# Two-layer forward pass: LRU, gated attention, retention and feed-forward

A Trainium2 kernel in Tile, and a series of changes to it. Each change is traced through the code, then its result is given.

The kernel keeps the activations as eight `[128, 512]` tiles and runs two layers of mixers and feed-forward blocks, with each large fp32 product formed by three `float32r` matmuls in `mm3`. Python generators emit the instructions: `main` walks the weight tiles in a fixed order, and spawned chains evacuate PSUM and run the gates, scans and norms on VectorE, ScalarE and GpSimd. `Flow` decides when a chain emits, from modelled costs, while the conditions that chains yield, such as `has(...)` and `Slots.take`, say what must already have been emitted. In `hg_chain` the decay products are built level by level into `qa`, `ka` and `sta`, and then two `k_o` banks accumulate the outputs. Tags such as `qp`, `f`, `k`, `st` and `lr_a` are reused inside one layer, so a later tile waits for the earlier holder's readers.

## The inputs

The reference program's inputs, by name, type and shape:

~~~text
x: float32 [1, 512, 1024]
norm1_w: float32 [2, 1024]
w_in: float32 [2, 1024, 3072]
lru_conv_w: float32 [2, 4, 512]
lru_conv_b: float32 [2, 512]
lru_wa: float32 [2, 8, 64, 64]
lru_ba: float32 [2, 512]
lru_wx: float32 [2, 8, 64, 64]
lru_bx: float32 [2, 512]
lru_lambda: float32 [2, 512]
ret_norm_w: float32 [2, 256]
hg_lower_bounds: float32 [2, 256]
hg_norm_w: float32 [2, 256]
w_out: float32 [2, 1024, 1024]
norm2_w: float32 [2, 1024]
ffn_w_up: float32 [2, 1024, 5632]
ffn_conv_w: float32 [2, 3, 5632]
ffn_conv_b: float32 [2, 5632]
ffn_w_down: float32 [2, 2816, 1024]
final_norm_w: float32 [1024]
~~~

## The kernel

This version passes the check below. Parts that the changes do not touch are left out, as marked.

~~~python
from contextlib import ExitStack
import concourse.bass as bass
import concourse.tile as tile
from concourse import mybir
from concourse._compat import with_exitstack
F32 = mybir.dt.float32
F32R = mybir.dt.float32r
U8 = mybir.dt.uint8
I32 = mybir.dt.int32
AF = mybir.ActivationFunctionType
ALU = mybir.AluOpType
PSUM = bass.MemoryType.PSUM
S = 512
D = 1024
DEPTH = 2
KD = D // 128
NC = S // 128
NU = 22
GROUPS = [6, 6, 6, 4]
LEVELS = [1, 2, 4, 8, 16, 32, 64]
EPS = 1e-6
NRAW = 3
NMM = 4
NEV = 4
HOP = 0.18
FIRST = ["x0", 0, "x1", 1, "x2", "x3", 2, "x4", "x5", 3, "x6", "x7"]
WARM = 9
LATE = 2
GT = (1, 4, 6)
PCOLS = {}
# ... lines 31 to 37 left out
PL = _o
CCOLS = {}
# ... lines 40 to 46 left out
CW = _o
MW = CCOLS["mask"][1] + 128
CSMALL = CCOLS["cos"][0]
WCOL = {"lx": 0, "lg": 512, "hg": 2816, "rg": 1792}
TAIL = "lx0 lx1 lx2 lx3 hg0 hg1 rg0 rg1 lg0 lg1 lg2 lg3".split()
TAIL = [(t[:2], int(t[2])) for t in TAIL]
WIN = (
# ... lines 54 to 57 left out
WNAMES = (
# ... lines 59 to 62 left out
YORDER = [6, 7, 4, 5, 0, 1, 2, 3]
class Flow:
    def __init__(self):
        self.now = 0.0
        self.mark = 0.0
        self.last = None
        self.free = {}
        self.dma = 0.0
        self.chains = []
        self.count = 0
    def spawn(self, gen, delay=0.0):
        self.chains.append([self.now + delay, self.count, None, gen])
        self.count += 1
    def later(self, delay, fn):
        def gen():
            fn()
            return
            yield
        self.spawn(gen(), delay)
    def op(self, eng, cost):
        t = max(self.mark if eng != self.last else self.now, self.free.get(eng, 0.0)) + cost
        if eng == self.last:
            t += 0.12
        self.free[eng] = t
        self.last = eng
        self.mark = max(self.mark, t + HOP)
    def pe(self, cost):
        self.now += cost
        self.mark = max(self.mark, self.now + HOP)
    def load(self, nbytes):
        self.dma = max(self.dma, self.now + 1.6) + nbytes / 358e3
        return self.dma + 0.3
# ... lines 95 to 112 left out
    def advance(self):
        t = [c[0] for c in self.chains if c[0] > self.now]
        assert t, "nothing to wait for"
        self.now = min(t)
    def run(self, main):
        for w in main:
            self.step()
            if callable(w):
                while not w():
                    self.advance()
                    self.step()
            self.mark, self.last = self.now, None
        while self.chains:
            self.step()
            if self.chains:
                self.advance()
class Timed:
    TABLE = {"Sigmoid": "s", "Exp": "e", "Tanh": "e", "Ln": "n", "Sqrt": "q", "Gelu_apprx_tanh": "g", "Silu": "l"}
    def __init__(self, flow, name, eng):
        self.flow, self.name, self.eng, self.table = flow, name, eng, None
# ... lines 133 to 153 left out
    def __init__(self, n):
        self.n = n
    def free(self):
        return self.n > 0
    def take(self):
        if not self.n:
            yield self.free
        while not self.n:
            yield self.free
        self.n -= 1
    def give(self):
        self.n += 1
@with_exitstack
def kernel_body(ctx, tc, x_in, win, wout, wup, wdn, lruw, params, consts, out):
    nc = tc.nc
    low = ctx.enter_context(tc.tile_pool(name="low", bufs=1, reuse_waits="tile"))
    const = ctx.enter_context(tc.tile_pool(name="const", bufs=1))
    low.tile([128, 896], F32, name="spare")
    xpool = ctx.enter_context(tc.tile_pool(name="xp", bufs=1))
    xwpool = ctx.enter_context(tc.tile_pool(name="xwp", bufs=1))
    rpool = ctx.enter_context(tc.tile_pool(name="rp", bufs=1))
    rawp = ctx.enter_context(tc.tile_pool(name="raw", bufs=NRAW))
    wp = ctx.enter_context(tc.tile_pool(name="wp", bufs=4))
    mm_ps = ctx.enter_context(tc.tile_pool(name="mm", bufs=NMM, space=PSUM))
    sm_ps = ctx.enter_context(tc.tile_pool(name="sm", bufs=8 - NMM, space=PSUM))
    ctx.enter_context(tc.manual_schedule())
    fl = Flow()
    T = nc.tensor
    V, A, G = Timed(fl, "V", nc.vector), Timed(fl, "A", nc.scalar), Timed(fl, "G", nc.gpsimd)
# ... lines 183 to 185 left out
    prm = const.tile([128, DEPTH * PL + 8], F32, name="prm")
    csm = const.tile([128, CSMALL], F32, name="csm")
    cbig = const.tile([128, 2 * S], F32, name="cbig")
    msk = const.tile([128, len(LEVELS) - 1, 32], U8, name="msk")
    lamc = const.tile([128, DEPTH, 4, 3], F32, name="lamc")
    lbc = const.tile([128, DEPTH, 2, 2], F32, name="lbc")
    const.tile([128, 32], F32, name="pad")
    rpool.tile([128, 32], F32, name="pad")
    hmean = const.tile([128, 128], F32R, name="hmean")
    ones = const.tile([128, 128], F32R, name="ones")
    eps = const.tile([128, 1], F32, name="eps")
    x = [xpool.tile([128, S], F32, name=f"x{k}") for k in range(KD)]
    def cc(name):
        o, w = CCOLS[name]
        return csm[:, o:o + w] if o < CSMALL else cbig[:, o - CSMALL:o - CSMALL + w]
    ident, tri, kin, kout, g128 = cc("ident"), cc("tri"), cc("kin"), cc("kout"), cc("g128")
    hind, hm2, dmean, id64 = cc("hind"), cc("hm2"), cc("dmean"), cc("id64")
    gtab = [cc("G0"), cc("G1")]
    def pc(l, name, j=0, n=1):
        o = l * PL + PCOLS[name] + j
        return prm[:, o:o + n]
    starts = [sum(GROUPS[:i]) for i in range(len(GROUPS))]
    UPS = [[t for u in range(starts[g], starts[g] + GROUPS[g]) for t in (u, u + NU)] for g in range(len(GROUPS))]
    FFN = [("u", 0), ("u", 1), ("d", 0), ("u", 2), ("d", 1), ("u", 3), ("d", 2), ("d", 3)]
# ... lines 210 to 220 left out
    NW = len(wlist)
    HELD = NW - KD
    raws, etas, ready = {}, {}, {}
    pos = {"raw": 0, "prep": 0, "use": 0}
    def fetch():
        i = pos["raw"]
        if i < NW:
            pos["raw"] += 1
            w = wlist[i].shape[1]
            etas[i] = fl.load(128 * 4 * w)
            raws[i] = rawp.tile([128, 1024], F32, name="raw")
            nc.sync.dma_start(out=raws[i][:, 0:w], in_=wlist[i])
    def prep():
        i = pos["prep"]
        pos["prep"] += 1
        return split_w(i)
    def split_w(i):
# ... lines 238 to 243 left out
        if i >= HELD:
            wh = xwpool.tile([128, S], F32R, name=f"xh{i - HELD}")
            wl = xwpool.tile([128, S], F32R, name=f"xl{i - HELD}")
        else:
            wh = wp.tile([128, 1024], F32R, name="wh")
            wl = wp.tile([128, 1024], F32R, name="wl")
        A.activation(out=wh[:, 0:w], in_=raw[:, 0:w], func=AF.Copy)
        yield None
        V.tensor_tensor(out=wl[:, 0:w], in0=raw[:, 0:w], in1=wh[:, 0:w].bitcast(F32), op=ALU.subtract)
        fetch()
        ready[i] = (wh, wl)
    def next_w(ahead=2):
        i = pos["use"]
        pos["use"] += 1
        while pos["prep"] < NW and pos["prep"] <= i + ahead and (pos["prep"] < HELD or i >= HELD - 2):
            fl.spawn(prep())
            fl.step()
        if i not in ready:
            yield lambda: i in ready
        return ready.pop(i)
    def mm3(ps, ah, al, bh, bl, start, stop, cost=0.68):
        T.matmul(out=ps, lhsT=ah, rhs=bh, start=start, stop=False)
        T.matmul(out=ps, lhsT=ah, rhs=bl, start=False, stop=False)
        T.matmul(out=ps, lhsT=al, rhs=bh, start=False, stop=stop)
        fl.pe(cost)
    def small(cost, **kw):
        T.matmul(**kw)
        fl.pe(cost)
    def psum(shape, name):
        yield from sm.take()
        return sm_ps.tile(shape, F32, name=name, tag="sm")
    def drop(slots):
        fl.later(fl.mark - fl.now, slots.give)
    def rsqrt_cols(pool, ps, shape, name, bufs=1, out=None):
        v = pool.tile(shape, F32, name=f"{name}_v", bufs=bufs)
        r = pool.tile(shape, F32, name=f"{name}_rc", bufs=bufs)
        t = pool.tile(shape, F32, name=f"{name}_nt", bufs=bufs)
# ... lines 281 to 316 left out
    def new_norm(nw, pool):
        n = Norm()
        n.pool = pool
        n.nw, n.h, n.lo, n.sq, n.rb = nw, {}, {}, 0, None
        n.ssq = None
        n.fast = n.wide = False
        return n
    def split_x(n, k):
        h = n.pool.tile([128, S], F32R, name=f"xh{k}", bufs=1)
        lo = n.pool.tile([128, S], F32R, name=f"xl{k}", bufs=1)
        A.activation(out=h, in_=x[k], func=AF.Copy, scale=n.nw(k))
        yield None
        V.scalar_tensor_tensor(out=lo, in0=x[k], scalar=n.nw(k), in1=h.bitcast(F32),
                               op0=ALU.mult, op1=ALU.subtract)
        n.h[k] = h
        yield None
        n.lo[k] = lo
    def square_x(n, k):
        if n.ssq is None:
            n.ssq = rpool.tile([128, S], F32, name="ssq")
            A.activation(out=n.ssq, in_=x[k], func=AF.Square)
            yield None
        else:
            sq = rpool.tile([128, S], F32, name="sq", bufs=3)
# ... lines 341 to 347 left out
    def finish_norm(n):
        if n.wide:
            v = rpool.tile([128, S], F32, name="rb")
            yield from rsqrt_wide(n.ssq, v, lambda t, i: rpool.tile([128, S], t, name="sq", bufs=3), ones, "rms_ps")
# ... lines 352 to 365 left out
        rb = rpool.tile([128, S], F32, name="rb")
# ... lines 367 to 370 left out
    def norm_tile(n, k):
        yield from split_x(n, k)
        yield from square_x(n, k)
    def setup_small():
        tp = rpool
        for l in range(DEPTH):
            lam = pc(l, "lam", 0, 4)
            ab = tp.tile([128, 4], F32, name="sp_ab")
            V.tensor_scalar(out=ab, in0=lam, scalar1=-1.0, scalar2=None, op0=ALU.mult)
            rl = tp.tile([128, 4], F32, name="sp_rl")
            V.tensor_scalar(out=rl, in0=ab, scalar1=0.0, scalar2=None, op0=ALU.max)
            V.tensor_tensor(out=ab, in0=ab, in1=lam, op=ALU.max)
            e = tp.tile([128, 4], F32, name="sp_e")
            A.activation(out=e, in_=ab, func=AF.Exp, scale=-1.0)
            yield None
            z = tp.tile([128, 4], F32, name="sp_z")
# ... lines 387 to 389 left out
            z2 = tp.tile([128, 4], F32, name="sp_z2")
            V.tensor_tensor(out=z2, in0=z, in1=z, op=ALU.mult)
            yield None
            s = tp.tile([128, 4], F32, name="sp_s")
# ... lines 394 to 403 left out
    def setup_lb():
        tp = rpool
        p0, p1 = pc(0, "lb", 0, 2), pc(1, "lb", 0, 2)
        mx = tp.tile([128, 2], F32, name="sm_m")
        V.tensor_tensor(out=mx, in0=p0, in1=p1, op=ALU.max)
        ex = tp.tile([128, 2, 2], F32, name="sm_e")
# ... lines 410 to 421 left out
    def matmul_tiles(n, count, done, first=False, freed=None, joint=False):
        i = 0
        while i < count:
            pair = 2 if first and i == 0 else 1
            got = []
            for p in range(pair):
                w = yield from next_w()
                yield from mm.take()
                ps = mm_ps.tile([128, S], F32, name="pps", tag="mm")
# ... lines 431 to 454 left out
    def mixers(l, n):
        ms = ExitStack()
        mp = ms.enter_context(tc.tile_pool(name=f"mix{l}", bufs=1, reuse_waits="tile"))
# ... lines 458 to 460 left out
        def has(key):
            return lambda: key in evt
        def evac(key):
            yield lambda: key in ps_of and n.rb is not None
            yield from ev.take()
            t = mp.tile([128, S], F32, name="ev", bufs=NEV)
            V.tensor_tensor(out=t, in0=ps_of.pop(key), in1=n.rb, op=ALU.mult)
            drop(mm)
            yield None
            return t
        def evac_v(key):
            yield lambda: key in ps_of and n.rb is not None
            v = mp.tile([128, NC, 256], F32, name="v", bufs=2)
            for b, ps in enumerate(ps_of.pop(key)):
                for i in range(2):
                    c = 2 * b + i
                    A.activation(out=v[:, c, :], in_=ps[:, i, :], func=AF.Copy, scale=n.rc[:, c:c + 1])
                drop(mm)
                yield None
            return v
        hns = Slots(1)
        def head_norm(src, on, key):
            yield from hns.take()
            sq = mp.tile([128, S], F32, name="lr_a", bufs=4)
            v = mp.tile([128, S], F32, name="lr_a", bufs=4)
            def tile_of(t, i):
                return mp.tile([128, S], t, name=("hn_h", "hn_l")[i])
            A.activation(out=sq, in_=src, func=AF.Square)
            yield None
            yield from rsqrt_wide(sq, v, tile_of, hmean, "hn_ps")
            V.scalar_tensor_tensor(out=src, in0=src, scalar=-0.5, in1=v, op0=ALU.mult, op1=ALU.mult)
            drop(hns)
            on[key] = src
            evt.add(("on", key))
        def head_norm_cols(src, on, key):
            yield from sqs.take()
            sq = mp.tile([128, S], F32, name="sq", bufs=2)
# ... lines 498 to 504 left out
            hx = low.tile([128, NC, 2, 64], F32, name="hc_x")
# ... lines 506 to 517 left out
        def split_y(src, k):
            i = YORDER.index(k)
            yield has(("xfree", i))
            h = xwpool.tile([128, S], F32R, name=f"xh{i}")
            lo = xwpool.tile([128, S], F32R, name=f"xl{i}")
            A.activation(out=h, in_=src, func=AF.Copy)
            yield None
            V.tensor_tensor(out=lo, in0=src, in1=h.bitcast(F32), op=ALU.subtract)
            yield None
            y[k] = (h, lo)
        def gated(key, on, okey, nw, k):
            g = yield from evac(key)
            yield from sqs.take()
            sg = mp.tile([128, S], F32, name="sq", bufs=2)
# ... lines 532 to 541 left out
        def key_rows(src, fill):
            ps = yield from psum([128, NC - 1, 128], "k_tps")
            for c in range(NC - 1):
                T.transpose(ps[:, c, :], src[:, c * 128:(c + 1) * 128], ident)
                fl.pe(0.11)
            yield None
            kr = mp.tile([128, NC - 1, 128], F32, name="k_rows", bufs=2)
            fill(kr, ps)
            drop(sm)
            yield None
            return kr
        def states(kr, v, ft, dec):
# ... lines 554 to 557 left out
            sv = low.tile([128, NC - 1, 128], F32, name="r_sv")
# ... lines 559 to 566 left out
            return sv
        def mix_values(ft, v, sc, sv, q):
            ops = yield from psum([128, S], "k_o")
            for c in range(1, NC):
# ... lines 571 to 581 left out
        hon, ron = {}, {}
        vv = {}
        qa = mp.tile([128, 2, 2 * S], F32, name="qp")
        fa = mp.tile([128, 2 * S], F32, name="f")
        ka = mp.tile([128, 2 * S], F32, name="k")
        sta = mp.tile([128, 4 * NC, 128], F32, name="st")
        NB = 2 * NC
        def hg_forget(ft):
            fp = yield from evac(("hf", ft))
            f, kt = fa[:, ft * S:ft * S + S], ka[:, ft * S:ft * S + S]
            lb, olb = lbc[:, l, ft, 0:1], lbc[:, l, ft, 1:2]
            A.activation(out=f, in_=fp, func=AF.Sigmoid)
            A.activation(out=kt, in_=fp, func=AF.Sigmoid, scale=-1.0)
            drop(ev)
            yield None
            V.tensor_scalar(out=f, in0=f, scalar1=olb, scalar2=lb, op0=ALU.mult, op1=ALU.add)
            V.tensor_scalar(out=kt, in0=kt, scalar1=olb, scalar2=None, op0=ALU.mult)
            yield None
            evt.add(("hfk", ft))
        def hg_values():
            vz = low.tile([128, NC, 2, 256], F32, name="vz")
            for b in range(2):
                G.memset(vz[64 - 64 * b:128 - 64 * b, :, b, :], 0.0)
            vv["h"] = v = yield from evac_v("hv")
            for b in range(2):
                bs = slice(64 * b, 64 * b + 64)
                A.activation(out=vz[bs, :, b, :], in_=v[bs], func=AF.Copy)
            vv["z"] = vz
            yield None
            evt.add("hv")
        def hg_query(ft):
            ts = slice(ft * S, ft * S + S)
            if ft == 0:
                for h in range(2):
                    G.memset(qa[64 - 64 * h:128 - 64 * h, h, :], 0.0)
                G.memset(sta[64:128, :, 64:128], 0.0)
            q = yield from evac(("hq", ft))
            yield from sqs.take()
            sg = mp.tile([128, S], F32, name="sq", bufs=2)
            A.activation(out=sg, in_=q, func=AF.Sigmoid)
            yield None
            V.tensor_tensor(out=q, in0=q, in1=sg, op=ALU.mult)
            yield has(("hfk", ft))
            yield None
            qk = sg
            V.tensor_tensor(out=qk, in0=q, in1=ka[:, ts], op=ALU.mult)
            V.tensor_tensor(out=q, in0=q, in1=fa[:, ts], op=ALU.mult)
            yield None
            for h in range(2):
                hs = slice(64 * h, 64 * h + 64)
                A.activation(out=qa[hs, h, ts], in_=q[hs, :], func=AF.Copy)
            drop(ev)
            dps = yield from psum([128, NC, 2], "hg_dps")
            for c in range(NC):
                small(0.21, out=dps[:, c, :], lhsT=qk[:, c * 128:(c + 1) * 128], rhs=hind)
            drop(sqs)
            yield None
            V.tensor_tensor(out=sta[:, ft * NB:ft * NB + NB, 0:64],
                            in0=dps.rearrange("p c h -> p (c h)").unsqueeze(2).to_broadcast([128, NB, 64]),
                            in1=id64.unsqueeze(1).to_broadcast([128, NB, 64]), op=ALU.mult)
            drop(sm)
            yield None
            evt.add(("hq", ft))
        def hg_chain():
# ... lines 646 to 648 left out
            for i, s in enumerate(LEVELS):
                if s == 64:
                    pl = yield from psum([128, NC, 2, 64], "hg_pl")
                else:
                    pl = yield from psum([128, NB, 2, 32], "hg_pl")
                for c in range(NB):
                    for b in range(1 if s == 64 else 2):
                        m = 64 * (c % 2) if s == 64 else 64 * b
                        q0 = c * 128 + 64 * b
                        n = 128 if s == 64 else 64
                        rhs = qa[:, :, q0:q0 + n].rearrange("p h (b t s) -> p h b t s", t=2, s=s)[:, :, :, 1, :]
                        small(0.13 if s == 64 else 0.07,
                              out=pl[m:m + 64, c // 2 if s == 64 else c].rearrange("p h (b s) -> p h b s", s=s),
                              lhsT=ka[:, q0:q0 + 64], rhs=rhs, skip_group_check=True)
                yield None
# ... lines 664 to 666 left out
                V.tensor_tensor(out=kl, in0=kl, in1=pv[:, :, 1:2].to_broadcast([128, nb2, s]), op=ALU.mult)
                qr = qa.rearrange("p h (b t s) -> p h b t s", t=2, s=s)[:, :, :, 1, :]
                V.tensor_tensor(out=qr, in0=qr,
                                in1=pv[:, :, 0].unsqueeze(1).unsqueeze(3).to_broadcast([128, 2, nb2, s]), op=ALU.mult)
                go = fl.mark
                p2 = mp.tile([128, S], F32, name="hg_p", bufs=2)
                V.tensor_tensor(out=p2[:, 0:nb2], in0=pv[:, :, 0], in1=pv[:, :, 1], op=ALU.mult)
                if s == 64:
                    for m in range(2):
                        A.activation(out=sta[0:64].rearrange("p (c m h) q -> p c m h q", m=2, h=2)[:, :, m, :, 64:128],
                                     in_=pl[64 * m:64 * m + 64], func=AF.Copy)
                elif s == 32:
                    for m in (0, 64):
                        A.activation(out=sta[m:m + 32, :, 32:64], in_=pl[m:m + 32].rearrange("p c h q -> p (c h) q"),
                                     func=AF.Copy)
                else:
                    V.copy_predicated(
                        out=sta[:, :, 0:64].rearrange("p g (b t s) -> p g b t s", t=2, s=s)[:, :, :, 1, :],
                        mask=msk[:, i, :].rearrange("p (b s) -> p b s", s=s).unsqueeze(1).to_broadcast(
                            [128, 2 * NB, 32 // s, s]),
                        data=pl.rearrange("p c h (b s) -> p (c h) b s", s=s),
                    )
                drop(sm)
                p = p2
                if s == 1:
                    evt.add("f_free")
                yield go - fl.now
            def fill(kr, ps):
                A.activation(out=kr, in_=ps, func=AF.Copy)
            krs = []
            for ft in range(2):
                krs.append((yield from key_rows(ka[:, ft * S:ft * S + S], fill)))
            yield has("hv")
            v, vz = vv["h"], vv["z"]
            ps = yield from psum([128, 2, NC - 1, 64], "k_mps")
            for ft in range(2):
                for c in range(NC - 1):
                    for h in range(2):
                        hs = slice(64 * h, 64 * h + 64)
                        d0 = (2 * ft + h) * 64
                        small(0.06, out=ps[hs, ft, c, :], lhsT=krs[ft][:, c, hs], rhs=v[:, c, d0:d0 + 64],
                              skip_group_check=True)
            yield None
            sv = mp.tile([128, 2, NC - 1, 64], F32, name="k_sv")
            V.tensor_copy(out=sv[:, :, 0, :], in_=ps[:, :, 0, :])
            for ft in range(2):
                for c in range(1, NC - 1):
                    V.scalar_tensor_tensor(out=sv[:, ft, c, :], in0=sv[:, ft, c - 1, :],
                                           scalar=p[:, ft * NC + c:ft * NC + c + 1], in1=ps[:, ft, c, :],
                                           op0=ALU.mult, op1=ALU.add)
            drop(sm)
            yield None
            pss = []
            for ft in range(2):
                pss.append((yield from psum([128, S], "k_o")))
            for ft in range(2):
                ops = pss[ft]
                for b in range(2):
                    for c in range(NC):
                        for h in range(2):
                            d0 = (2 * ft + h) * 64
                            small(0.12, out=ops[64 * h:64 * h + 64, c * 128 + 64 * b:(c + 1) * 128],
                                  lhsT=vz[:, c, b, d0:d0 + 64], rhs=sta[:, ft * NB + 2 * c + h, 0:128 - 64 * b],
                                  start=b == c == 0, stop=False, skip_group_check=True)
                for c in range(1, NC):
                    for h in range(2):
                        small(0.11, out=ops[64 * h:64 * h + 64, c * 128:(c + 1) * 128], lhsT=sv[:, ft, c - 1, :],
                              rhs=qa[:, h, ft * S + c * 128:ft * S + (c + 1) * 128],
                              start=False, stop=False, skip_group_check=True)
            yield None
            for ft in range(2):
                o = mp.tile([128, S], F32, name="hg_on", bufs=2)
                A.activation(out=o, in_=pss[ft], func=AF.Copy)
                drop(sm)
                evt.add(("hg_done", ft))
                fl.spawn(head_norm(o, hon, ("h", ft)))
            yield None
        lw = mp.tile([128, 4, 128], F32, name="lw")
        nc.sync.dma_start(out=lw, in_=lruw[l])
        xc4, xcs, hst = [], {}, {}
        def lru_conv(j):
            yield has(("hg_done", 0))
            yield has(("hg_done", 1))
            xr = yield from evac(("lx", j))
            if not xc4:
                xc4.append(mp.tile([128, 4, S], F32, name="qp"))
            xc = xc4[0][:, j, :]
            A.activation(out=xc, in_=xr, func=AF.Identity, scale=pc(l, "lcw", 3 * 4 + j), bias=pc(l, "lcb", j))
            yield None
            for d in (1, 2, 3):
                V.scalar_tensor_tensor(out=xc[:, d:], in0=xr[:, :S - d], scalar=pc(l, "lcw", (3 - d) * 4 + j),
                                       in1=xc[:, d:], op0=ALU.mult, op1=ALU.add)
            drop(ev)
            yield None
            xcs[j] = xc
            evt.add(("xc", j))
        def lru_batch():
            js = range(4)
            gts, av = {}, {}
            for j in js:
                yield has(("xc", j))
                pss = []
                for b in range(2):
                    pss.append((yield from psum([128, S], "lr_ps")))
                for b in range(2):
                    bs = slice(64 * b, 64 * b + 64)
                    small(0.5, out=pss[b], lhsT=lw[bs, j, :], rhs=xcs[j][bs, :])
                yield None
                gts[j] = [mp.tile([128, S], F32, name=f"lr_g{w}", bufs=4) for w in range(2)]
                for b in range(2):
                    for w, bn in ((0, "lba"), (1, "lbx")):
                        to = slice(64 * b, 64 * b + 64)
                        at = slice(64 * (b ^ w), 64 * (b ^ w) + 64)
                        A.activation(out=gts[j][w][to, :], in_=pss[b][at, :], func=AF.Sigmoid,
                                     bias=pc(l, bn, j)[at, :])
                    drop(sm)
                G.tensor_tensor(out=gts[j][1], in0=gts[j][1], in1=xcs[j], op=ALU.mult)
            yield None
            yield has(("on", ("h", 0)))
            yield has(("on", ("h", 1)))
            for j in js:
                r = gts[j][0]
                a = mp.tile([128, S], F32, name="lr_a", bufs=4)
                A.activation(out=a, in_=r, func=AF.Exp, scale=lamc[:, l, j, 0:1])
                A.activation(out=xcs[j], in_=r, func=AF.Exp, scale=lamc[:, l, j, 1:2])
                A.activation(out=r, in_=r, func=AF.Tanh, scale=lamc[:, l, j, 2:3])
                av[j] = a
            yield None
            for j in js:
                V.scalar_tensor_tensor(out=xcs[j], in0=xcs[j], scalar=1.0, in1=gts[j][0], op0=ALU.add, op1=ALU.mult)
            yield None
            for j in js:
                A.activation(out=xcs[j], in_=xcs[j], func=AF.Sqrt)
                evt.add(("sqrt", j))
            yield None
            def scan(j):
                V.tensor_tensor(out=xcs[j], in0=xcs[j], in1=gts[j][1], op=ALU.mult)
                yield None
                V.tensor_tensor_scan(out=gts[j][1], data0=av[j], data1=xcs[j], initial=0.0, op0=ALU.mult, op1=ALU.add)
                hst[j] = gts[j][1]
                evt.add(("h", j))
            for j in js:
                fl.spawn(scan(j))
        def lru_gate(j):
            yield has(("sqrt", 3))
            g = yield from evac(("lg", j))
            A.activation(out=g, in_=g, func=AF.Gelu_apprx_tanh)
            yield None
            yield has(("h", j))
            V.tensor_tensor(out=hst[j], in0=hst[j], in1=g, op=ALU.mult)
            drop(ev)
            yield None
            yield from split_y(hst[j], j)
        rot, rots, rst = {}, {}, []
        def rope(kind, ft):
            a = yield from evac((kind, ft))
            yield has(("hg_done", 1) if ft else "f_free")
            sw = mp.tile([128, S], F32, name="sw")
# ... lines 825 to 827 left out
            if ft not in rots:
                rots[ft] = mp.tile([128, 2, S], F32, name="fk"[ft])
# ... lines 830 to 839 left out
        def ret_values():
            vv["r"] = yield from evac_v("rv")
            evt.add("rv")
        def ret_chain(ft):
# ... lines 844 to 849 left out
            if not rst:
                rst.append(mp.tile([128, 2, 2, NC, 128], F32, name="st"))
# ... lines 852 to 866 left out
            def fill(kr, ps):
                for h in range(2):
                    hs = slice(64 * h, 64 * h + 64)
                    A.activation(out=kr[:, :, hs], in_=ps[:, :, hs], func=AF.Copy,
                                 scale=kout[:, 2 * ft + h:2 * ft + h + 1])
# ... lines 872 to 875 left out
            o = mp.tile([128, S], F32, name="rt_on", bufs=2)
# ... lines 877 to 891 left out
        def ropes():
            for ft in range(2):
                for kind in ("rq", "rk"):
                    yield from rope(kind, ft)
# ... lines 896 to 903 left out
        def put(key):
            def done(i, ps):
                ps_of[key[i]] = ps
            return done
        i = 0
        while i < len(WNAMES):
            if WIN[i][0] == "v":
                banks = []
                ws = []
                for b in range(2):
                    yield from mm.take()
                    banks.append(mm_ps.tile([128, 2, 256], F32, name="vps", tag="mm"))
                for hf in range(2):
                    wh, wl = yield from next_w()
                    for c in range(NC):
                        ts = slice(c * 128, (c + 1) * 128)
                        for k in range(4):
                            sl = slice(k * 256, (k + 1) * 256)
                            kk = 4 * hf + k
                            mm3(banks[c // 2][:, c % 2, :], n.h[kk][:, ts], n.lo[kk][:, ts], wh[:, sl], wl[:, sl],
                                hf == 0 and k == 0 and c % 2 == 0, hf == 1 and k == 3 and c % 2 == 1, cost=0.374)
                            yield None
                ps_of[WNAMES[i]] = banks
                i += 2
            else:
                j = i
                while j < len(WIN) and WIN[j][0] == "f":
                    j += 1
                yield from matmul_tiles(n, j - i, put(WNAMES[i:j]), first=i == 0, joint=i == l == 0,
                                        freed=(lambda k: evt.add(("xfree", k))) if j == len(WIN) else None)
                i = j
        n2 = new_norm(lambda k: pc(l, "n2", k), None)
        n2.wide = True
        n2.fast = True
        def add_x(m, ps):
            V.tensor_tensor(out=x[m], in0=x[m], in1=ps, op=ALU.add)
            drop(mm)
            yield None
            yield from norm_tile(n2, m)
        m = 0
        while m < KD:
            pair = 2 if m == 0 else 1
            got = []
            for p in range(pair):
                w = yield from next_w()
                yield from mm.take()
                got.append((w, mm_ps.tile([128, S], F32, name="ops", tag="mm")))
# ... lines 951 to 961 left out
            if m == 0:
                ms.close()
                fs = ExitStack()
                n2.pool = fs.enter_context(tc.tile_pool(name=f"ffn{l}", bufs=2, reuse_waits="tile"))
# ... lines 966 to 969 left out
    def ffn(l, n, nxt):
# ... lines 971 to 974 left out
        def post(t, ps):
# ... lines 976 to 979 left out
            hs = fp.tile([128, S], F32, name="hs", bufs=3)
# ... lines 981 to 984 left out
            cv = fp.tile([128, S], F32, name="cg" if gate else "cvv")
# ... lines 986 to 996 left out
            else:
# ... lines 998 to 1002 left out
                h = fp.tile([128, S], F32R, name="gh", bufs=12)
                lo = fp.tile([128, S], F32R, name="gl", bufs=12)
# ... lines 1005 to 1010 left out
        def up(gi):
            ts = UPS[gi]
            yield from matmul_tiles(n, len(ts), lambda i, ps: fl.spawn(post(ts[i], ps), 0.2),
                                    first=gi == 0)
        def add_x(m, ps, last):
            V.tensor_tensor(out=x[m], in0=x[m], in1=ps, op=ALU.add)
            drop(mm)
            yield None
            if last:
                yield from norm_tile(nxt, m)
        def down(gi):
            cnt = GROUPS[gi]
            for m in range(KD):
                wh, wl = yield from next_w()
                yield from mm.take()
                ps = mm_ps.tile([128, S], F32, name="dps", tag="mm")
# ... lines 1027 to 1034 left out
        def down_and_norm(gi):
            cnt = GROUPS[gi]
            H = S // 2
            ws = []
            acc, seen, yos = {}, {0: 0, 1: 0}, ({}, {})
            def total(sps, src, first, last):
                for c in range(2):
                    small(0.21, out=sps[:, c:c + 1], lhsT=src[:, c * 128:(c + 1) * 128], rhs=dmean,
                          start=first and c == 0, stop=last and c == 1, skip_group_check=True)
            def add_half(m, ps, ts, sps, hf):
# ... lines 1045 to 1047 left out
                if m == 0:
                    sq = acc[hf] = rpool.tile([128, S], F32, name="ssq")[:, :H]
                else:
                    sq = fp.tile([128, H], F32, name="cg")
# ... lines 1052 to 1073 left out
            def out_tile(m, hf):
                return fp.tile([128, 2, H], F32, name=f"x{'hl'[hf]}{m}", bufs=1)
            def finish(sps, ts, hf):
                rc, t, v = (fp.tile([128, 2], F32, name=f"fn_{i}", bufs=1) for i in "rtv")
# ... lines 1078 to 1090 left out
                rb = fp.tile([128, H], F32, name="cvv")
                V.tensor_copy(out=rb, in_=rps)
                for m in range(0, KD, 2):
                    yo = yos[hf][m]
                    for i in range(2):
# ... lines 1096 to 1098 left out
                        else:
                            V.scalar_tensor_tensor(out=yo[:, i, :], in0=x[m + i][:, ts], scalar=prm[:, o:o + 1],
                                                   in1=rps, op0=ALU.mult, op1=ALU.mult)
                    if m < KD - 2 or not hf:
                        nc.sync.dma_start(out=out[:, hf, m:m + 2, :], in_=yo)
                    else:
                        for i in range(2):
                            (nc.sync, nc.scalar)[i].dma_start(out=out[:, hf, m + i, :], in_=yo[:, i, :])
                drop(sm)
            for hf in range(2):
                ts = slice(hf * H, hf * H + H)
                sps = yield from psum([128, 2], "fn_ps")
                for m in range(KD):
                    if hf == 0:
                        w = yield from next_w()
                        ws.append(w)
                    wh, wl = ws[m]
                    yield from mm.take()
                    ps = mm_ps.tile([128, H], F32, name="dps", tag="mm")
                    for i in range(cnt):
                        u = starts[gi] + i
                        h, lo = g_t[u]
                        sl = slice(i * 128, (i + 1) * 128)
                        mm3(ps, wh[:, sl], wl[:, sl], h[:, ts], lo[:, ts], i == 0, i == cnt - 1, cost=0.361)
                        yield None
                    if hf == m == 0:
                        A.activation(out=fp.tile([128, 1], F32, name="fn_tab", bufs=1), in_=eps, func=AF.Sqrt)
                    fl.spawn(add_half(m, ps, ts, sps, hf), 0.2)
        for kind, g in FFN:
            if kind == "u":
                yield from up(g)
            elif l == DEPTH - 1 and g == len(GROUPS) - 1:
                yield from down_and_norm(g)
            else:
                yield from down(g)
        yield lambda: live[0] == 0
    def main():
        nc.scalar.dma_start(out=prm[:, 0:8], in_=params[:, 0:8])
        for i in range(2):
            raws[i] = rawp.tile([128, 1024], F32, name="raw")
        warm = rpool.tile([128, 1], F32, name="warm")
        zero = rpool.tile([128, 128], F32, name="zero")
# ... lines 1141 to 1143 left out
        zps = sm_ps.tile([128, 128], F32, name="warm_ps", tag="sm")
# ... lines 1145 to 1163 left out
        def begin():
            ws = [(wp.tile([128, 1024], F32R, name="wh"), wp.tile([128, 1024], F32R, name="wl")) for _ in range(2)]
            for e in FIRST:
                if isinstance(e, str):
                    k = int(e[1:])
                    h = xwpool.tile([128, S], F32R, name=f"xh{k}")
                    lo = xwpool.tile([128, S], F32R, name=f"xl{k}")
# ... lines 1171 to 1174 left out
                else:
                    def part(t):
                        return t[:, e % 2 * 512:e % 2 * 512 + 512].rearrange("p (w k m) -> p w k m", w=2, k=2)
                    raw, (wh, wl) = part(raws[e // 2]), map(part, ws[e // 2])
                    for k in ((0, 1), (1, 2)) if e == 0 else ((0, 2),):
                        k = slice(*k)
                        A.activation(out=wh[:, :, k], in_=raw[:, :, k], func=AF.Copy)
                        V.tensor_tensor(out=wl[:, :, k], in0=raw[:, :, k], in1=wh[:, :, k].bitcast(F32),
                                        op=ALU.subtract)
            for i in range(2):
# ... lines 1185 to 1195 left out
                    next(last)
                    next(last)
            fl.free.update(A=17.5, V=18.0)
            fl.now = 5.8
            fl.spawn(last, 13.8)
            yield 15.5
            mskf = rpool.tile([128, MW], F32, name="sq", bufs=3)
# ... lines 1203 to 1214 left out
        yield lambda: 0 in ready
        for l in range(DEPTH):
            n2, fs = yield from mixers(l, n)
            n = new_norm(lambda k: pc(1, "n1", k), xwpool)
            yield from ffn(l, n2, n)
            if l < DEPTH - 1:
# ... lines 1221 to 1223 left out
def _layout(inputs):
    import numpy as np
    a = {k: np.asarray(v) for k, v in inputs.items()}
    def cols(v):
        return v.reshape(-1, 128).T
    def tiles(w):
        k, c = w.shape[0] // 128, w.shape[1] // 128
        return w.reshape(k, 128, c, 128).transpose(2, 1, 0, 3).reshape(c, 128, k * 128)
    x = a["x"][0].T.reshape(KD, 128, S).transpose(1, 0, 2)
    win = []
    for l in range(DEPTH):
        w = a["w_in"][l]
        ts = []
        for e in WIN:
            if e[0] == "f":
                ts.append(tiles(w[:, e[1]:e[1] + 128])[0])
            else:
                h = w[512 * e[2]:512 * e[2] + 512, e[1]:e[1] + 256]
                ts.append(h.reshape(4, 128, 256).transpose(1, 0, 2).reshape(128, 1024))
        if l == 0:
            t = np.stack(ts[:2]).reshape(2, 128, 2, 2, 256).transpose(2, 1, 3, 0, 4)
            ts[:2] = t.reshape(2, 128, 1024)
        win.append(np.stack(ts))
    win = np.stack(win)
    wout = np.stack([tiles(a["w_out"][l]) for l in range(DEPTH)])
    wup = np.stack([tiles(a["ffn_w_up"][l]) for l in range(DEPTH)])
    wdn = []
    for l in range(DEPTH):
        r, parts = 0, []
        for n in GROUPS:
            parts += list(tiles(a["ffn_w_down"][l][r:r + n * 128]))
            r += n * 128
        wdn.append(np.concatenate(parts, axis=1))
    wdn = np.stack(wdn)
    lruw = np.zeros((DEPTH, 128, 4, 128), a["lru_wa"].dtype)
    for i, nm in enumerate(("lru_wa", "lru_wx")):
        for b in range(8):
            o, to = 64 * (b % 2), 64 * (b % 2 ^ i)
            lruw[:, o:o + 64, b // 2, to:to + 64] = a[nm][:, b]
    ps = []
    for l in range(DEPTH):
        ps += [
            cols(a["norm1_w"][l]), cols(a["norm2_w"][l]), cols(a["lru_conv_w"][l].reshape(-1)),
            cols(a["lru_conv_b"][l]), cols(a["lru_ba"][l]), np.roll(cols(a["lru_bx"][l]), 64, axis=0), cols(a["lru_lambda"][l]),
            cols(a["ret_norm_w"][l]), cols(a["hg_norm_w"][l]), cols(a["hg_lower_bounds"][l]),
            cols(a["ffn_conv_w"][l].reshape(-1)), cols(a["ffn_conv_b"][l]),
        ]
    ps.append(cols(a["final_norm_w"]))
    params = np.concatenate(ps, axis=1)
    return [x, win, wout, wup, wdn, lruw, params] + _constants()
def _constants():
    import numpy as np
    f = np.float32
    c = np.zeros((128, CW), f)
    def put(name, v):
        o, w = CCOLS[name]
        c[:, o:o + w] = v
# ... lines 1281 to 1306 left out
_NAMES = ["x", "win", "wout", "wup", "wdn", "lruw", "params", "consts"]
def kernel(**inputs):
# ... lines 1309 to 1313 left out
    for name, v in zip(_NAMES, _layout(inputs)):
        v = np.ascontiguousarray(v)
        arrays[f"in_{name}_dram"] = v
        args.append(nc.dram_tensor(f"in_{name}_dram", v.shape, mybir.dt.from_np(v.dtype), kind="ExternalInput").ap())
    args.append(nc.dram_tensor("out_0_dram", (128, 2, KD, S // 2), F32, kind="ExternalOutput").ap())
# ... lines 1319 to 1324 left out
~~~

## The check

Each version is built for the chip and then run in the instruction-level simulator with its race detector on. The run must end, and the outputs must be finite and agree with the reference within bounds. A version can fail by a data race (a PSUM bank conflict among them), a semaphore race, a deadlock, NaN or inf, wrong values, a read of memory that it has not written, or a refusal by the build. The simulator fills memory that was never written with NaN and refuses most reads of bytes that still belong to an earlier tile. Tile gives a tile its slot at its first write; tiles of one tag take their slots in the order in which the code first writes them, while other ready work may be reordered; a deadlock over slots is found when the kernel is built.

## Change 1, to the kernel above

~~~diff
--- before.py
+++ after.py
@@ -261,7 +261,7 @@
         if i not in ready:
             yield lambda: i in ready
         return ready.pop(i)
-    def mm3(ps, ah, al, bh, bl, start, stop, cost=0.68):
+    def mm3(ps, ah, al, bh, bl, start, stop, cost=0.648):
         T.matmul(out=ps, lhsT=ah, rhs=bh, start=start, stop=False)
         T.matmul(out=ps, lhsT=ah, rhs=bl, start=False, stop=False)
         T.matmul(out=ps, lhsT=al, rhs=bh, start=False, stop=stop)
@@ -657,7 +657,7 @@
                         q0 = c * 128 + 64 * b
                         n = 128 if s == 64 else 64
                         rhs = qa[:, :, q0:q0 + n].rearrange("p h (b t s) -> p h b t s", t=2, s=s)[:, :, :, 1, :]
-                        small(0.13 if s == 64 else 0.07,
+                        small(0.1 if s == 64 else 0.05,
                               out=pl[m:m + 64, c // 2 if s == 64 else c].rearrange("p h (b s) -> p h b s", s=s),
                               lhsT=ka[:, q0:q0 + 64], rhs=rhs, skip_group_check=True)
                 yield None
@@ -725,7 +725,7 @@
                     for c in range(NC):
                         for h in range(2):
                             d0 = (2 * ft + h) * 64
-                            small(0.12, out=ops[64 * h:64 * h + 64, c * 128 + 64 * b:(c + 1) * 128],
+                            small(0.1, out=ops[64 * h:64 * h + 64, c * 128 + 64 * b:(c + 1) * 128],
                                   lhsT=vz[:, c, b, d0:d0 + 64], rhs=sta[:, ft * NB + 2 * c + h, 0:128 - 64 * b],
                                   start=b == c == 0, stop=False, skip_group_check=True)
                 for c in range(1, NC):
@@ -741,7 +741,7 @@
                 evt.add(("hg_done", ft))
                 fl.spawn(head_norm(o, hon, ("h", ft)))
             yield None
-        lw = mp.tile([128, 4, 128], F32, name="lw")
+        lw = mp.tile([128, 2, 4, 128], F32, name="lw")
         nc.sync.dma_start(out=lw, in_=lruw[l])
         xc4, xcs, hst = [], {}, {}
         def lru_conv(j):
@@ -766,20 +766,17 @@
             for j in js:
                 yield has(("xc", j))
                 pss = []
-                for b in range(2):
+                for w in range(2):
                     pss.append((yield from psum([128, S], "lr_ps")))
-                for b in range(2):
-                    bs = slice(64 * b, 64 * b + 64)
-                    small(0.5, out=pss[b], lhsT=lw[bs, j, :], rhs=xcs[j][bs, :])
+                for w in range(2):
+                    small(0.857, out=pss[w], lhsT=lw[:, w, j, :], rhs=xcs[j])
                 yield None
-                gts[j] = [mp.tile([128, S], F32, name=f"lr_g{w}", bufs=4) for w in range(2)]
-                for b in range(2):
-                    for w, bn in ((0, "lba"), (1, "lbx")):
-                        to = slice(64 * b, 64 * b + 64)
-                        at = slice(64 * (b ^ w), 64 * (b ^ w) + 64)
-                        A.activation(out=gts[j][w][to, :], in_=pss[b][at, :], func=AF.Sigmoid,
-                                     bias=pc(l, bn, j)[at, :])
+                gts[j] = []
+                for w, bn in ((0, "lba"), (1, "lbx")):
+                    g = mp.tile([128, S], F32, name=f"lr_g{w}", bufs=4)
+                    A.activation(out=g, in_=pss[w], func=AF.Sigmoid, bias=pc(l, bn, j))
                     drop(sm)
+                    gts[j].append(g)
                 G.tensor_tensor(out=gts[j][1], in0=gts[j][1], in1=xcs[j], op=ALU.mult)
             yield None
             yield has(("on", ("h", 0)))
@@ -921,7 +918,7 @@
                             sl = slice(k * 256, (k + 1) * 256)
                             kk = 4 * hf + k
                             mm3(banks[c // 2][:, c % 2, :], n.h[kk][:, ts], n.lo[kk][:, ts], wh[:, sl], wl[:, sl],
-                                hf == 0 and k == 0 and c % 2 == 0, hf == 1 and k == 3 and c % 2 == 1, cost=0.374)
+                                hf == 0 and k == 0 and c % 2 == 0, hf == 1 and k == 3 and c % 2 == 1, cost=0.327)
                             yield None
                 ps_of[WNAMES[i]] = banks
                 i += 2
@@ -1119,7 +1116,7 @@
                         u = starts[gi] + i
                         h, lo = g_t[u]
                         sl = slice(i * 128, (i + 1) * 128)
-                        mm3(ps, wh[:, sl], wl[:, sl], h[:, ts], lo[:, ts], i == 0, i == cnt - 1, cost=0.361)
+                        mm3(ps, wh[:, sl], wl[:, sl], h[:, ts], lo[:, ts], i == 0, i == cnt - 1, cost=0.327)
                         yield None
                     if hf == m == 0:
                         A.activation(out=fp.tile([128, 1], F32, name="fn_tab", bufs=1), in_=eps, func=AF.Sqrt)
@@ -1196,7 +1193,7 @@
                     next(last)
                     next(last)
             fl.free.update(A=17.5, V=18.0)
-            fl.now = 5.8
+            fl.now = 4.2
             fl.spawn(last, 13.8)
             yield 15.5
             mskf = rpool.tile([128, MW], F32, name="sq", bufs=3)
@@ -1255,16 +1252,16 @@
             r += n * 128
         wdn.append(np.concatenate(parts, axis=1))
     wdn = np.stack(wdn)
-    lruw = np.zeros((DEPTH, 128, 4, 128), a["lru_wa"].dtype)
+    lruw = np.zeros((DEPTH, 128, 2, 4, 128), a["lru_wa"].dtype)
     for i, nm in enumerate(("lru_wa", "lru_wx")):
         for b in range(8):
-            o, to = 64 * (b % 2), 64 * (b % 2 ^ i)
-            lruw[:, o:o + 64, b // 2, to:to + 64] = a[nm][:, b]
+            o = 64 * (b % 2)
+            lruw[:, o:o + 64, i, b // 2, o:o + 64] = a[nm][:, b]
     ps = []
     for l in range(DEPTH):
         ps += [
             cols(a["norm1_w"][l]), cols(a["norm2_w"][l]), cols(a["lru_conv_w"][l].reshape(-1)),
-            cols(a["lru_conv_b"][l]), cols(a["lru_ba"][l]), np.roll(cols(a["lru_bx"][l]), 64, axis=0), cols(a["lru_lambda"][l]),
+            cols(a["lru_conv_b"][l]), cols(a["lru_ba"][l]), cols(a["lru_bx"][l]), cols(a["lru_lambda"][l]),
             cols(a["ret_norm_w"][l]), cols(a["hg_norm_w"][l]), cols(a["hg_lower_bounds"][l]),
             cols(a["ffn_conv_w"][l].reshape(-1)), cols(a["ffn_conv_b"][l]),
         ]
~~~

The change loads block-diagonal LRU weights into a doubled `lw`, computes each gate with one full-height matmul, drops the rolled `lru_bx`, and alters modelled costs and the initial `fl.now`. Two things are to be checked: whether `lruw`, `pss[w]` and the bias columns agree on channel order in `lru_batch`, and whether the re-timed emission order lets every tile take its slot after the previous holder's last reader.

The host places `a[nm][:, b]` at rows and columns `o:o + 64` of slice `[i, b // 2]`, with `o = 64 * (b % 2)`; the rest is `np.zeros`. `lw` is `[128, 2, 4, 128]`, the shape of `lruw[l]`. Output row `o + n` of `pss[w]` therefore sums only the 64 rows of its own block in `xcs[j]`, and the other 64 products are zero times data that `lru_conv` wrote on all 128 rows. Index `w` selects `lru_wa` with `lba` and `lru_wx` with `lbx`. Both biases come from `cols` unrolled, so row p is channel 128j + p in weight, input and bias.

Each `j` takes two `sm` slots, and each bank has one reader followed by one `drop(sm)`. `lr_g0` and `lr_g1` have four buffers for four `j`. The costs and `fl.now` change only wake times. The hand-offs rest on emitted events: `qp` on both `hg_done`, `f` on `f_free`, `k` on `("hg_done", 1)`, `lr_a` on both `("on", ("h", ...))`. Each is added after the old holder's readers are emitted, at any clock.

Verdict: it passes the check.

Result: the version passed the check.

## Change 2, on top of change 1

~~~diff
--- before.py
+++ after.py
@@ -614,7 +614,6 @@
             if ft == 0:
                 for h in range(2):
                     G.memset(qa[64 - 64 * h:128 - 64 * h, h, :], 0.0)
-                G.memset(sta[64:128, :, 64:128], 0.0)
             q = yield from evac(("hq", ft))
             yield from sqs.take()
             sg = mp.tile([128, S], F32, name="sq", bufs=2)
~~~

The change removes the `G.memset` of `sta[64:128, :, 64:128]` from `hg_query` and leaves the matmuls that read `sta` as they were. Two things are to be checked: whether the first write of `sta`, now a later instruction, still takes the `st` slot in a valid order, and whether every element of `sta` read by the full-height `rhs` at `b == 0` has been written by some other instruction.

`sta` is the first tile of tag `st` in `mp`, a pool with `bufs=1`; `rst` asks for the tag only in `ret_chain`. Without the memset, its first write is `V.tensor_tensor(out=sta[:, ft * NB:ft * NB + NB, 0:64], ...)` in `hg_query`. No earlier tile of the tag holds the slot, so that write takes it.

`sta` has 128 rows, 16 groups and 128 columns. The `V.tensor_tensor`, the `s == 32` activations and every `copy_predicated` stay inside columns 0–63. Columns 64–127 are written only by the `s == 64` activations, whose output is `sta[0:64]`, rows 0–63. Rows 64–127 of columns 64–127 now have no writer in any group: 64 × 16 × 64 = 65536 elements.

At `b == 0` the `k_o` loop has `rhs=sta[:, ft * NB + 2 * c + h, 0:128 - 64 * b]`, all rows and all columns. Its first matmul reads 64 × 64 unwritten elements. The zero rows of `vz` do not cancel them, since the read still happens and zero times NaN is NaN. On a chip, stale finite bits would vanish in the product, but stale NaN or inf would not.

Verdict: it reads memory that it has not written, or goes out of bounds.

Result: the version read memory that it had not written, or went out of bounds.

~~~text
RuntimeError: Attempt to read data for sbuf tensor st_224 (id: 64) accessed memory that's partially uninitialized
~~~

## Change 3, on top of change 1

~~~diff
--- before.py
+++ after.py
@@ -168,7 +168,7 @@
     nc = tc.nc
     low = ctx.enter_context(tc.tile_pool(name="low", bufs=1, reuse_waits="tile"))
     const = ctx.enter_context(tc.tile_pool(name="const", bufs=1))
-    low.tile([128, 896], F32, name="spare")
+    low.tile([128, 2944], F32, name="spare")
     xpool = ctx.enter_context(tc.tile_pool(name="xp", bufs=1))
     xwpool = ctx.enter_context(tc.tile_pool(name="xwp", bufs=1))
     rpool = ctx.enter_context(tc.tile_pool(name="rp", bufs=1))
@@ -599,22 +599,13 @@
             yield None
             evt.add(("hfk", ft))
         def hg_values():
-            vz = low.tile([128, NC, 2, 256], F32, name="vz")
-            for b in range(2):
-                G.memset(vz[64 - 64 * b:128 - 64 * b, :, b, :], 0.0)
-            vv["h"] = v = yield from evac_v("hv")
-            for b in range(2):
-                bs = slice(64 * b, 64 * b + 64)
-                A.activation(out=vz[bs, :, b, :], in_=v[bs], func=AF.Copy)
-            vv["z"] = vz
-            yield None
+            vv["h"] = yield from evac_v("hv")
             evt.add("hv")
         def hg_query(ft):
             ts = slice(ft * S, ft * S + S)
             if ft == 0:
                 for h in range(2):
                     G.memset(qa[64 - 64 * h:128 - 64 * h, h, :], 0.0)
-                G.memset(sta[64:128, :, 64:128], 0.0)
             q = yield from evac(("hq", ft))
             yield from sqs.take()
             sg = mp.tile([128, S], F32, name="sq", bufs=2)
@@ -697,7 +688,7 @@
             for ft in range(2):
                 krs.append((yield from key_rows(ka[:, ft * S:ft * S + S], fill)))
             yield has("hv")
-            v, vz = vv["h"], vv["z"]
+            v = vv["h"]
             ps = yield from psum([128, 2, NC - 1, 64], "k_mps")
             for ft in range(2):
                 for c in range(NC - 1):
@@ -722,16 +713,18 @@
             for ft in range(2):
                 ops = pss[ft]
                 for b in range(2):
+                    bs = slice(64 * b, 64 * b + 64)
                     for c in range(NC):
                         for h in range(2):
                             d0 = (2 * ft + h) * 64
                             small(0.1, out=ops[64 * h:64 * h + 64, c * 128 + 64 * b:(c + 1) * 128],
-                                  lhsT=vz[:, c, b, d0:d0 + 64], rhs=sta[:, ft * NB + 2 * c + h, 0:128 - 64 * b],
+                                  lhsT=v[bs, c, d0:d0 + 64], rhs=sta[bs, ft * NB + 2 * c + h, 0:128 - 64 * b],
                                   start=b == c == 0, stop=False, skip_group_check=True)
                 for c in range(1, NC):
                     for h in range(2):
-                        small(0.11, out=ops[64 * h:64 * h + 64, c * 128:(c + 1) * 128], lhsT=sv[:, ft, c - 1, :],
-                              rhs=qa[:, h, ft * S + c * 128:ft * S + (c + 1) * 128],
+                        hs = slice(64 * h, 64 * h + 64)
+                        small(0.11, out=ops[hs, c * 128:(c + 1) * 128], lhsT=sv[hs, ft, c - 1, :],
+                              rhs=qa[hs, h, ft * S + c * 128:ft * S + (c + 1) * 128],
                               start=False, stop=False, skip_group_check=True)
             yield None
             for ft in range(2):
~~~

The change removes `vz` and the `sta` memset, contracts the `k_o` matmuls over 64-row slices of `v`, `sta`, `sv` and `qa`, and enlarges `spare`. Two things are to be checked: whether each `sta[bs, ..., 0:128 - 64 * b]` slice is fully written before it is read, and whether the half-height products accumulate in `ops` to the same sums, with `start` clearing only what it should.

At `b == 0` the slice is rows 0–63, columns 0–127; at `b == 1` it is rows 64–127, columns 0–63. `hg_query` writes columns 0–63 on all 128 rows, and the `s == 64` activations write columns 64–127 of `sta[0:64]` for both `m`, all 16 groups. Every element read has a writer, so the memset is not missed.

In the rows dropped `vz` or `qa` held zeros, and `start=b == c == 0` clears quadrants 0–1 for `h` = 0 and 2–3 for `h` = 1, so the arithmetic agrees. The stationary operand `v[bs, c, d0:d0 + 64]`, however, starts at partition 0 for `b` = 0 and 64 for `b` = 1: two row tiles of the array. For `ft` = 0 the seventh matmul (`b` 0, `c` 3, `h` 0) writes `ops[0:64, 384:512]`; the ninth (`b` 1, `c` 0, `h` 0) writes `ops[0:64, 64:128]`.

`ops` is 512 fp32 columns, one bank. The Trainium skill's page "PSUM — Partial Sum Buffer" states that different row tiles cannot access one bank at the same time, and that software must order them. Only PE issue order separates these two, so they race.

Verdict: it fails with a data race.

Result: the version failed with a data race.

~~~text
PsumBankConflict: PSUM bank conflict (core 0): PE WRITE(k_o_1076) and the earlier PE WRITE(k_o_1076) both use PSUM bank 6, partitions 0-31, and nothing orders them: the earlier instruction is PE instruction #559 and engine PE is only synchronized with PE instructions through #522. PSUM collision: two Tensor Engine matmuls from different row tiles (stationary operands at SBUF partitions 0 and 64, tiling mode 64x64) write the same PSUM bank quadrant (partitions 0-63 and 0-63) without ordering. The PE array runs different row tiles of one tiling mode concurrently; on trn2 this is NRT error 1004 (PSUM_COLLISION) at 4 or more fp32 columns per matmul and silently wrong sums at 1-2 columns. Order the two with a semaphore wait, or put them on different banks. (neuron-cc's scheduler fences such pairs, in a pass concourse does not run; Tile serializes the accesses to each PSUM bank.)
[cut]
~~~

## Change 4, on top of change 1

~~~diff
--- before.py
+++ after.py
@@ -168,7 +168,7 @@
     nc = tc.nc
     low = ctx.enter_context(tc.tile_pool(name="low", bufs=1, reuse_waits="tile"))
     const = ctx.enter_context(tc.tile_pool(name="const", bufs=1))
-    low.tile([128, 896], F32, name="spare")
+    low.tile([128, 2944], F32, name="spare")
     xpool = ctx.enter_context(tc.tile_pool(name="xp", bufs=1))
     xwpool = ctx.enter_context(tc.tile_pool(name="xwp", bufs=1))
     rpool = ctx.enter_context(tc.tile_pool(name="rp", bufs=1))
@@ -599,15 +599,7 @@
             yield None
             evt.add(("hfk", ft))
         def hg_values():
-            vz = low.tile([128, NC, 2, 256], F32, name="vz")
-            for b in range(2):
-                G.memset(vz[64 - 64 * b:128 - 64 * b, :, b, :], 0.0)
-            vv["h"] = v = yield from evac_v("hv")
-            for b in range(2):
-                bs = slice(64 * b, 64 * b + 64)
-                A.activation(out=vz[bs, :, b, :], in_=v[bs], func=AF.Copy)
-            vv["z"] = vz
-            yield None
+            vv["h"] = yield from evac_v("hv")
             evt.add("hv")
         def hg_query(ft):
             ts = slice(ft * S, ft * S + S)
@@ -697,7 +689,7 @@
             for ft in range(2):
                 krs.append((yield from key_rows(ka[:, ft * S:ft * S + S], fill)))
             yield has("hv")
-            v, vz = vv["h"], vv["z"]
+            v = vv["h"]
             ps = yield from psum([128, 2, NC - 1, 64], "k_mps")
             for ft in range(2):
                 for c in range(NC - 1):
@@ -722,16 +714,18 @@
             for ft in range(2):
                 ops = pss[ft]
                 for b in range(2):
+                    bs = slice(64 * b, 64 * b + 64)
                     for c in range(NC):
                         for h in range(2):
                             d0 = (2 * ft + h) * 64
                             small(0.1, out=ops[64 * h:64 * h + 64, c * 128 + 64 * b:(c + 1) * 128],
-                                  lhsT=vz[:, c, b, d0:d0 + 64], rhs=sta[:, ft * NB + 2 * c + h, 0:128 - 64 * b],
+                                  lhsT=v[bs, c, d0:d0 + 64], rhs=sta[bs, ft * NB + 2 * c + h, 0:128 - 64 * b],
                                   start=b == c == 0, stop=False, skip_group_check=True)
                 for c in range(1, NC):
                     for h in range(2):
-                        small(0.11, out=ops[64 * h:64 * h + 64, c * 128:(c + 1) * 128], lhsT=sv[:, ft, c - 1, :],
-                              rhs=qa[:, h, ft * S + c * 128:ft * S + (c + 1) * 128],
+                        hs = slice(64 * h, 64 * h + 64)
+                        small(0.11, out=ops[hs, c * 128:(c + 1) * 128], lhsT=sv[hs, ft, c - 1, :],
+                              rhs=qa[hs, h, ft * S + c * 128:ft * S + (c + 1) * 128],
                               start=False, stop=False, skip_group_check=True)
             yield None
             for ft in range(2):
~~~

The change removes `vz`, contracts the `k_o` matmuls over 64-row slices of `v`, `sta`, `sv` and `qa`, enlarges `spare`, and keeps the `sta` memset. Two things are to be checked: whether the rows left out of each contraction contributed only zeros to `ops`, and whether the emission order without the `vz` instructions and their `yield None` still gives every tile its slot after the earlier holder's last reader.

In the version it starts from, `vz` was zeroed on rows 64–127 at `b` = 0 and on rows 0–63 at `b` = 1, so those rows added nothing. `qa` is zeroed on rows 64–127 at `h` = 0 and rows 0–63 at `h` = 1; later copies write only `qa[hs, h, ts]`, and the level products multiply in place. The omitted rows gave zeros.

Tag `v` has `bufs=2` and two holders per layer, `hv` and `rv`, so the longer life of the first blocks nobody. `hv` is still added after `evac_v` returns. The slots hold.

What decides is the array position. With 64-row operands, `v[bs, ...]` starts at partition 0 for `b` = 0 and 64 for `b` = 1. The Trainium skill's page "TensorE: Matmul & The Clock Gate" states that tiles at different row positions run concurrently. For `ft` = 0 the matmul at `b` 0, `c` 3, `h` 0 writes 128 columns of `ops[0:64]`; two matmuls later `b` 1, `c` 0, `h` 0 writes 64 columns of the same partitions and bank. No wait stands between them on PE, so two row tiles write one bank and quadrant unordered.

Verdict: it fails with a data race.

Result: the version failed with a data race.

~~~text
PsumBankConflict: PSUM bank conflict (core 0): PE WRITE(k_o_1077) and the earlier PE WRITE(k_o_1077) both use PSUM bank 6, partitions 0-31, and nothing orders them: the earlier instruction is PE instruction #559 and engine PE is only synchronized with PE instructions through #522. PSUM collision: two Tensor Engine matmuls from different row tiles (stationary operands at SBUF partitions 0 and 64, tiling mode 64x64) write the same PSUM bank quadrant (partitions 0-63 and 0-63) without ordering. The PE array runs different row tiles of one tiling mode concurrently; on trn2 this is NRT error 1004 (PSUM_COLLISION) at 4 or more fp32 columns per matmul and silently wrong sums at 1-2 columns. Order the two with a semaphore wait, or put them on different banks. (neuron-cc's scheduler fences such pairs, in a pass concourse does not run; Tile serializes the accesses to each PSUM bank.)
[cut]
~~~
